# A change to a kernel

A Trainium2 kernel in raw Bass. Each change is traced through the code before it is run; then its result is given, and at the end why.

## The inputs

From the reference program:

~~~python
D_MODEL = 1024
BATCH = 1
SEQ = 512
DEPTH = 2
D_FF = 2816
EPS = 1e-6
FOURIER_GROUPS = 8
FOURIER_GROUP_DIM = 128
FOURIER_WIDTH = FOURIER_GROUPS * FOURIER_GROUP_DIM
DIL_PAIRS = ((128, 1), (512, 4), (2048, 16))
DIL_HEADS_PER_GROUP = 2
DIL_HEAD_DIM = 64
DIL_HEADS = DIL_HEADS_PER_GROUP * len(DIL_PAIRS)
DIL_WIDTH = DIL_HEADS * DIL_HEAD_DIM
DIL_OUT_WIDTH = DIL_HEADS_PER_GROUP * DIL_HEAD_DIM
DIFF_HEADS = 4
DIFF_HEAD_DIM = 64
DIFF_QK_WIDTH = DIFF_HEADS * 2 * DIFF_HEAD_DIM
DIFF_V_DIM = 2 * DIFF_HEAD_DIM
DIFF_V_WIDTH = DIFF_HEADS * DIFF_V_DIM
SUBLN_EPS = 1e-5
Q_BLOCK = 128
IN_WIDTH = FOURIER_WIDTH + 3 * DIL_WIDTH + 2 * DIFF_QK_WIDTH + DIFF_V_WIDTH
N_BRANCHES = 3
NUM_BUCKETS = 32
MAX_DISTANCE = 1024
N_BIAS_HEADS = DIL_HEADS + DIFF_HEADS
NEG_INF = -1e30
DEPTH_2 = 1
MEM_LEN = 256
ATTN_HEADS = 8
ATTN_KV_HEADS = 2
ATTN_HEAD_DIM = 64
ATTN_GROUP = ATTN_HEADS // ATTN_KV_HEADS
WINDOW = 128
ATTN_BLOCK = 128
ROPE_THETA = 10000.0
DN_HEADS = 4
def setup_inputs(seed=0):
    out = dict(first_inputs(seed))
    for name, value in second_inputs(seed + 1).items():
        if name != "x":
            out[name + "_2"] = value
    return out
def setup_inputs(seed=0):
    import zlib
    import numpy as np
    out = dict(_drawn_inputs(seed))
    spreads = {}
    factors = {'b_gate': 7.071,
     'g_dn_out_2': 4.432,
     'attn_sink_2': 8.0,
     'g_mix_post_2': 3.453,
     'g_cross_pre_2': 4.494,
     'g_mem_2': 2.917,
     'g_cross_post_2': 13.168,
     'g_ffn_pre_2': 11.047,
     'g_ffn_post_2': 22.847}
    for name, (base, spread) in spreads.items():
        noise = np.random.default_rng([zlib.crc32(name.encode()), seed]).standard_normal(out[name].shape)
        drawn = base * np.exp(spread * noise) if base else spread * noise
        out[name] = __import__('jax').numpy.asarray(drawn.astype(out[name].dtype))
    for name, factor in factors.items():
        out[name] = (out[name] * factor).astype(out[name].dtype)
    return out
~~~

## The kernel

This version passes the check below. Parts that the changes do not touch are left out, as marked.

~~~python
from contextlib import ExitStack, contextmanager
import numpy as np
import concourse.bass as bass
from concourse import mybir
F32 = mybir.dt.float32
F32R = mybir.dt.float32r
I32 = mybir.dt.int32
ALU = mybir.AluOpType
ACT = mybir.ActivationFunctionType
AX = mybir.AxisListType
ds = bass.ds
P = 128
S = 512
D = 1024
KT = D // P
LAYERS = 2
FF_PARTS = (6, 8, 8)
LANE_JOBS = 454
# ... lines 19 to 26 left out
    def __init__(self, first, carrier=None):
        self.first = first
# ... lines 29 to 31 left out
    def now(self, key):
        value = self.n.get(key, self.first.get(key, 0))
        for reg, per in self.loops:
            if per.get(key, 0):
                value = reg * per[key] + value
        return value
    def up(self, key, by=1):
        self.n[key] = self.n.get(key, self.first.get(key, 0)) + by
        return by
    def next(self, key, by=1):
        self.up(key, by)
        return self.now(key)
# ... lines 44 to 163 left out
        pair = np.stack([weight_jobs(gate[:, cols]), weight_jobs(up[:, cols])], 1)
# ... lines 165 to 167 left out
def build(nc, jobs, x_in, small_in, mem_in, pos_in, rel_in, lam_in, dft_in, hot_in, eye_in,
          window_in, chunk_in, swap_in, rows8_in, out):
    NJ = jobs.shape[0]
    with ExitStack() as ctx:
        def sb(name, shape, dt=F32):
            return ctx.enter_context(nc.sbuf_tensor(name, shape, dt))
        def sem(name):
            return ctx.enter_context(nc.semaphore(name))
# ... lines 176 to 187 left out
        pt = sb("pt", [P, 30, S])
# ... lines 189 to 194 left out
        rows_dram = nc.dram_tensor("rows_dram", (16, S), F32, kind="Internal").ap()
# ... lines 196 to 199 left out
        banks = ctx.enter_context(nc.psum_tensor("ps", [P, 8, S], F32))
        ps = [banks[:, i] for i in range(8)]
        x_in_part = [sem(f"x_in_part{i}") for i in range(4)]
        raw_full = [[sem(f"raw_full{i}_half{half}") for half in range(2)] for i in range(2)]
        hi_done = [sem(f"hi_done{i}") for i in range(2)]
        job_half = [sem(f"job_half{i}") for i in range(2)]
        lo_done = [sem(f"lo_done{i}") for i in range(2)]
        job_done = [sem(f"job_done{i}") for i in range(2)]
        evac = [sem(f"evac{i}") for i in range(2)]
        names = """loaded setup_in mixer_in mem_loaded tile_squared par_ready vec_ready vec_stored tab_full
            silu_done h_done m_hi_done m_ready square_done acc_step u_hi_done u_ready stat_done std_done
            dve_step act_step out_done z_full z_act folded middle_full middle_copied pq_full q_copied y_done vt_full vt_done sc_full sc_free
            max_done exp_done prob_done tr_full tr_copied pv_full pv_copied ut_full ut_copied
            rows_full rows_copied mixw_exp mixw_done shares_stored shares_in oT_done total_done
# ... lines 214 to 220 stand in the diff
         max_done, exp_done, prob_done, tr_full, tr_copied, pv_full, pv_copied, ut_full, ut_copied,
         rows_full, rows_copied, mixw_exp, mixw_done, shares_stored, shares_in, oT_done, total_done,
# ... lines 223 to 229 stand in the diff
        FIRST |= {"lo0": 2, "lo1": 2, "rope_done": 2, "dn_copied": 2, "rows_copied": 2, "z_act": 2, "y_done": 2}
        JOB = {f"{k}{s}": 1 for k in ("job", "evac") for s in range(2)}
# ... lines 232 to 234 left out
        ident = eye[:, 0:P]
# ... lines 236 to 266 left out
        AQ, AK, AV, DQ, DK, DV, AB, DG, AO = 0, 4, 5, 6, 10, 14, 18, 19, 24
# ... lines 268 to 271 left out
        window = tabt[:, 7, 0:3 * P]
# ... lines 273 to 279 stand in the diff
        rs_mem_columns = stats[:, 408:410]
        gcol = stats[:, 96:128].rearrange("p (c r) -> p c r", c=4)
        bcol = stats[:, 128:160].rearrange("p (c r) -> p c r", c=4)
        beg = stats[:, 192:224].rearrange("p (c r) -> p c r", c=4)
        eg = stats[:, 160:192].rearrange("p (c r) -> p c r", c=4)
        decay_ends = [[stats[:, 224 + 8 * d + 16 * i:232 + 8 * d + 16 * i] for i in range(2)] for d in range(2)]
        LANE = [[T[:, i] for i in range(7)], [pt[:, i] for i in range(6)] + [pt[:, 23]]]
        chunk_terms = (chunk_terms0, chunk_terms1)
        chunk_mm, chunk_dve, chunk_act = (chunk_mm0, chunk_mm1), (chunk_dve0, chunk_dve1), (chunk_act0, chunk_act1)
        turned, turn_copied = (turned0, turned1), (turn_copied0, turn_copied1)
        rows_in, decay_done = (rows_in0, rows_in1), (decay_done0, decay_done1)
        cross_full, own_full, own_done = (cross_full0, cross_full1), (own_full0, own_full1), (own_done0, own_done1)
        next_ready, next_full = (next_ready0, next_ready1), (next_full0, next_full1)
        query_state = (query_state0, query_state1)
        weights_ready, values_ready, keys_ready = (weights_ready0, weights_ready1), (values_ready0, values_ready1), (keys_ready0, keys_ready1)
        key_sums, key_scales = stats[:, 16:32], stats[:, 48:64]
        query_scales, query_squares = stats[:, 32:48], stats[:, 64:80]
        g_of, beta_of = [pt[:, 28], pt[:, 29]], [pt[:, AB], T[:, 7]]
        mem_squares = rs[:, :]
        beta_rows = T[0:8, 7]
        g_rows = pt[0:8, AB]
# ... lines 301 to 320 left out
        def four(t):
            return t.rearrange("p (h n) -> p h n", h=4)
        def corner_mask(d, m):
            return chunk[:, (7 * d + m) * P:(7 * d + m) * P + 64]
        CORNERS = (slice(0, 64), slice(64, 128))
        solve_banks = [banks[:, 4 * d:4 * d + 2] for d in range(2)]
        new_at, update_at, turn_at = 0, P, 2 * P
        def lane_bank(d, name):
            return ps[4 * d + ("level", "b2", "b0", "own").index(name)]
        def turn_bank(d, m):
            return lane_bank(d, "b2")[:, turn_at:S] if m < 3 else lane_bank(d, "b0")[:, 0:256]
        def incl_mask(d):
            return chunk[:, (14 + d) * P:(15 + d) * P]
# ... lines 334 to 366 left out
        def _(pool):
            def low(s, half):
                w = half_of(half)
                pool.tensor_tensor(w_lo[:, s, w], raw[:, s, w], w_hi[:, s, w].bitcast(F32), ALU.subtract).then_inc(lo_done[s], 1)
            for s in range(2):
                pool.sem_inc(lo_done[s], 2)
            def jobs_low(first, end):
                with pool.Fori(first, end) as i:
                    for s in range(2):
# ... lines 376 to 400 stand in the diff
                    pool.wait_ge(chunk_mm[d], solved + 11)
                    pool.tensor_tensor(four(LANE[d][0]), pt[:, DV:DV + 4, cs],
                                       bcol[:, ch, 4 * d:4 * d + 4][:, :, None].broadcast_to([P, 4, P]), ALU.mult).then_inc(values_ready[d], 1)
                for d in range(2 if s < 3 else 0):
                    ch = s if d == 0 else 3 - s
                    cs = slice(ch * P, ch * P + P)
# ... lines 407 to 413 stand in the diff
            for s in range(4):
                lane_low(s)
            def add_terms(first, at, tiles):
# ... lines 417 to 426 stand in the diff
            job_low(1, FFN_JOBS // 2)
            jobs_low(FFN_JOBS // 2 + 1, NJ // 2)
            if NJ % 2:
                for half in range(2):
                    pool.wait_ge(hi_done[0], NJ // 2 * 2 + half + 1)
# ... lines 432 to 434 left out
        def _(pe):
# ... lines 436 to 714 left out
            def second():
                ready = (u_ready, c.now("u"))
                c.up("u", 8)
                job(0, u_hi, u_lo, ready=ready)
# ... lines 719 to 725 stand in the diff
                    pe.matmul(ps[2 + i % 2][:, :], swap, pt[:, TILE_OF[i]], start=True, stop=True).then_inc(rope_full, c.up("rope_full"))
                window_attention()
                for s in range(2):
                    pe.wait_ge(evac[s], c.now(f"evac{s}"))
# ... lines 730 to 763 left out
            def window_attention():
# ... lines 765 to 805 left out
                def outputs_turned(f):
                    if f != 1:
                        pe.wait_ge(ut_copied, free + max(f - 1, 0))
                    if f == 0:
                        pe.wait_ge(pv_copied, c.now("pv_copied"))
# ... lines 811 to 816 stand in the diff
                        turn_tile(2 + i % 2, pt[:, DK + i])
                    for f in range(2 * pair, 2 * pair + 2):
                        outputs_turned(f)
            def turn_tile(bank, src):
                pe.wait_ge(dn_copied, c.take("dn_copied") - 1)
                for r in range(4):
# ... lines 823 to 857 stand in the diff
            def head_out(h):
# ... lines 859 to 861 left out
                pe.wait_ge(ut_copied, c.take("ut_copied"))
# ... lines 863 to 865 left out
            def new_part(d, m):
                nt, xc, level = four(LANE[d][0]), LANE[d][2][:, 0:256], lane_bank(d, "level")
# ... lines 868 to 906 left out
            def lane_pe(d, step, stage):
# ... lines 908 to 910 left out
                level, b0, own, b2 = (four(lane_bank(d, n)[:, :]) for n in ("level", "b0", "own", "b2"))
# ... lines 912 to 915 left out
                def keys_by(other, cs):
                    for h in range(4):
                        mm = pe.matmul(own[:, h], pt[:, DK + h, cs], pt[:, other + h, cs], start=True, stop=True)
                    mm.then_inc(own_full[d], c.up(f"own{d}"))
                def turn_next(d):
                    pe.wait_ge(next_ready[d], c.next(f"next{d}"))
# ... lines 922 to 924 left out
                def queries_state(d):
                    at = (step if d == 0 else 3 - step) * P
                    for h in range(4):
                        mm = pe.matmul(four(lane_bank(d, "own")[:, :])[:, h], pt[:, DQ + h, at:at + P], four(LANE[d][6])[:, h], start=True, stop=True)
                    mm.then_inc(query_state[d], c.up(f"qs{d}"))
                if stage == 0 and step == 0:
                    keys_by(DK, cs)
# ... lines 932 to 937 stand in the diff
                    m, half = divmod(stage, 2)
                    if half == 0 and m < 3:
                        ready(2 if m == 1 and step else 1)
                        turn(d, m)
                        if d == 1:
                            for lane in range(2):
                                pe.wait_ge(turn_copied[lane], c.next(f"turn_copied{lane}"))
# ... lines 945 to 1011 left out
            def cross():
                ready = (u_ready, c.now("u"))
                c.up("u", 8)
                def scores(h, q2):
                    if q2 == 0:
                        for s in range(2):
                            pe.wait_ge(evac[s], c.now(f"evac{s}"))
                    pe.wait_ge(sc_free, c.take("sc_free"))
                    for q in range(2):
                        qs = slice((2 * q2 + q) * P, (2 * q2 + q) * P + P)
                        for k in range(2):
                            mm = pe.matmul(ps[2][:, q * 256:q * 256 + 256], pt[:, 2 * h + k, qs], pt[:, 8 + 2 * h + k, 0:256],
                                           start=k == 0, stop=k == 1)
                    mm.then_inc(sc_full, c.up("sc_full"))
                scores(0, 0)
                pe.wait_ge(vm_done, 1)
                for h in range(4):
                    for q2 in range(2):
                        if q2:
                            scores(h, 1)
                        if h < 3:
                            job(q2, m_hi, m_lo)
                        else:
                            part_of_job(q2, u_hi, u_lo, range(6), ready)
                        pe.wait_ge(prob_done, c.next("prob"))
                        pe.wait_ge(tr_copied, c.take("tr_copied"))
                        for q in range(2):
                            for t in range(2):
                                mm = pe.transpose(ps[4][:, t * 256 + q * P:t * 256 + q * P + P], T[:, 0, q * 256 + t * P:q * 256 + t * P + P], ident)
                        mm.then_inc(tr_full, c.up("tr_full"))
                    if h < 3:
                        scores(h + 1, 0)
                    pe.wait_ge(tr_copied, c.now("tr_copied"))
                    pe.wait_ge(pv_copied, c.take("pv_copied"))
                    for f in range(2):
                        for t in range(2):
                            mm = pe.matmul(ps[5 + f][:, :], vm(2 * h + f, t), T[:, 2 + t], start=t == 0, stop=t == 1)
                    mm.then_inc(pv_full, c.up("pv_full"))
                for s in range(2):
                    part_of_job(s, u_hi, u_lo, range(6, KT), ready)
# ... lines 1052 to 1065 left out
        def _(act):
# ... lines 1067 to 1071 left out
            def split(s, half):
                if half == 0:
                    act.wait_ge(raw_full[s][0], c.next(f"raw{s}", 16))
                    act.wait_ge(job_half[s], c.take(f"half{s}"))
                else:
                    act.wait_ge(raw_full[s][1], c.now(f"raw{s}"))
                    act.wait_ge(job_done[s], c.take(f"slot{s}"))
                act.activation(w_hi[:, s, half_of(half)], raw[:, s, half_of(half)], ACT.Copy).then_inc(hi_done[s], 1)
# ... lines 1080 to 1251 left out
                    act.sem_inc(ut_copied, c.up("ut_copied"))
# ... lines 1253 to 1304 left out
            def step(ins):
                ins.then_inc(act_step, c.up("act"))
                act.wait_ge(act_step, c.now("act"))
# ... lines 1308 to 1336 left out
            def second():
                c.up("u", U_BEFORE)
                c.up("acc", ACC_BEFORE)
# ... lines 1340 to 1346 stand in the diff
                skip(0)
# ... lines 1348 to 1414 left out
            def window_attention():
# ... lines 1416 to 1419 left out
                def exps(u):
# ... lines 1421 to 1427 left out
                    act.activation(sink, sink, ACT.Exp).then_inc(exp_done, c.up("exp"))
                def soft_rows():
                    act.wait_ge(row_terms, c.next("terms"))
                    e = ktok[0:8, 0]
                    step(act.activation(e, e, ACT.Exp))
                    act.activation(stats[0:8, 88:89], small[0:8, A_LOG:A_LOG + 1], ACT.Exp)
                    act.activation(e, e, ACT.Ln, bias=ones[0:8, 0:1]).then_inc(row_exps, c.up("exps"))
                exps(0)
# ... lines 1436 to 1441 stand in the diff
                    pump(1 - u % 2)
# ... lines 1443 to 1450 left out
                    if u == 14:
                        act.activation(beta_rows, pt[32:40, AB], ACT.Sigmoid).then_inc(row_exps, c.up("exps"))
                        act.wait_ge(row_exps, c.now("exps"))
                        act.dma_start(rows_dram[8:16], beta_rows).then_inc(rows_stored, 16)
# ... lines 1455 to 1489 stand in the diff
                        for i in range(stage - 1, stage + 1):
                            turned_tile((3, 7)[i % 2], pt[:, DV + i])
# ... lines 1492 to 1494 left out
                    elif (d, s, stage) == (0, 0, 12):
                        act.wait_ge(corners_clear, 2)
                    memory_act(d, s, stage, (0, 2, 3))
                    if stage < SOLVE and stage > 1 and stage % 2 == 0:
# ... lines 1499 to 1505 left out
                        if stage == 2 and s < 3 and (s or d):
                            if s == 0:
                                act.wait_ge(rows_stored, 32)
# ... lines 1509 to 1515 stand in the diff
                        act.wait_ge(chunk_mm[d], c.next(f"mm{d}", 13))
                        ins = act.activation(LANE[d][2], lane_bank(d, "b0")[:, :], ACT.Copy)
                        if s:
                            ins = act.activation(LANE[d][0], lane_bank(d, "level")[:, :], ACT.Copy)
# ... lines 1520 to 1530 stand in the diff
                act.activation(rs_first[:, :], ps[4][:, :], ACT.Sqrt, bias=eps[:, 0:1], scale=1.0 / D).then_inc(std_done, c.up("std"))
                act.wait_ge(row_terms, c.next("terms"))
                act.activation(stats[:, 0:16], stats[:, 0:16], ACT.Sqrt, bias=eps[:, 0:1], scale=1.0 / P).then_inc(row_exps, c.up("exps"))
# ... lines 1534 to 1561 left out
            def cross():
                def values_out(h):
                    act.wait_ge(pv_full, c.next("pv_full"))
                    for f in range(2):
                        act.activation(tile(u_hi, 2 * h + f), ps[5 + f][:, :], ACT.Copy).then_inc(u_hi_done, c.up("u_hi"))
                for h in range(4):
                    pump(1)
                    for q2 in range(2):
                        act.wait_ge(max_done, c.next("max"))
                        for q in range(2):
                            ins = act.activation(T[:, 0, q * 256:q * 256 + 256], ps[2][:, q * 256:q * 256 + 256], ACT.Exp, scale=0.0625,
                                                 bias=stats[:, 48 + q:49 + q], accum_out=stats[:, 52 + q:53 + q])
                        ins.then_inc(exp_done, c.up("exp"))
                        if q2 == 0:
                            if h:
                                values_out(h - 1)
                            if h < 3:
                                pump(0)
                                skip(0)
                                skip(1)
                        act.wait_ge(tr_full, c.next("tr_full"))
                        act.activation(T[:, 2:4, q2 * 256:q2 * 256 + 256], ps[4][:, :].rearrange("p (t n) -> p t n", t=2), ACT.Copy).then_inc(tr_copied, c.up("tr_copied"))
                values_out(3)
# ... lines 1585 to 1612 left out
        def _(dve):
# ... lines 1614 to 1627 left out
            def step(ins):
                ins.then_inc(dve_step, c.up("dve"))
                dve.wait_ge(dve_step, c.now("dve"))
# ... lines 1631 to 1648 left out
            def lower(k, src=None):
                dve.wait_ge(m_hi_done, c.next("m_hi"))
                dve.tensor_tensor(tile(m_lo, k), hf if src is None else src, tile(m_hi, k).bitcast(F32), ALU.subtract).then_inc(m_ready, c.up("m"))
# ... lines 1652 to 1791 left out
                    dve.sem_inc(logits_ready, c.up("logits_ready"))
# ... lines 1793 to 1933 left out
            def second():
# ... lines 1935 to 1972 left out
                for part, n in enumerate(FF_PARTS):
# ... lines 1974 to 1982 left out
                    if part:
                        with c.loop(dve, 4, JOB if part == 1 else {**JOB, "square": 2, "acc": 2}) as i:
                            for s in range(2):
                                dve.wait_ge(job_done[s], c.next(f"job{s}"))
                                dst = tile(pt, i * 2 + s)
                                dve.tensor_tensor(dst, dst, ps[s][:, :], ALU.add).then_inc(evac[s], c.up(f"evac{s}"))
# ... lines 1989 to 1991 left out
                for k in (0, 1, 5, 2, 3, 6, 4, 7):
                    if k in LAST_BY_VECTOR:
                        step(scaled_term(k, 0, "g_ffn_post"))
                        dve.tensor_tensor(x[:, k], x[:, k], pt[:, k], ALU.add).then_inc(own_x_done, 1)
                    else:
# ... lines 1997 to 2003 stand in the diff
                step(dve.tensor_scalar(k, k, ROUND, None, ALU.subtract))
# ... lines 2005 to 2011 left out
            def rotate(i):
                turned_part, tile_of = T[:, 2 + i % 2], pt[:, TILE_OF[i]]
                dve.wait_ge(evac[i % 2], c.now(f"evac{i % 2}"))
                dve.wait_ge(rope_full, c.next("rope_full"))
                step(dve.tensor_tensor(turned_part, ps[2 + i % 2][:, :], sin, ALU.mult))
# ... lines 2017 to 2022 stand in the diff
# ... lines 2023 to 2058 left out
                    dve.tensor_scalar(z, z, 0.0, None, ALU.max).then_inc(row_terms, c.up("terms"))
# ... lines 2060 to 2080 left out
                for u in range(16):
# ... lines 2082 to 2089 left out
                    elif u < 15:
# ... lines 2091 to 2115 stand in the diff
                    dve.wait_ge(conv_silu, i - 1)
                tap = lambda t: small[:, CONV + 5 * i + t:CONV + 5 * i + t + 1]
                step(dve.tensor_scalar(dst, src, tap(2), None, ALU.mult))
                for t in (0, 1, 3, 4):
                    to, frm = (slice(2 - t, S), slice(0, S - 2 + t)) if t < 2 else (slice(0, S + 2 - t), slice(t - 2, S))
                    ins = dve.scalar_tensor_tensor(out=dst[:, to], in0=src[:, frm], scalar=tap(t), in1=dst[:, to], op0=ALU.mult, op1=ALU.add)
                    if t < 4:
                        step(ins)
# ... lines 2124 to 2142 stand in the diff
                for d, chunk_step, stage in lane_stages():
# ... lines 2144 to 2146 left out
                    if (d, chunk_step) == (1, 3) and stage in (6, 8):
                        for lane in range(2):
                            dve.wait_ge(chunk_dve[lane], c.now(f"cd{lane}"))
# ... lines 2150 to 2154 left out
                dve.tensor_tensor(stats[:, 0:16], stats[:, 0:16], query_squares, ALU.mult).then_inc(row_terms, c.up("terms"))
# ... lines 2156 to 2206 left out
            def lane_dve(d, s, stage):
                ch = s if d == 0 else 3 - s
                cs = slice(ch * P, ch * P + P)
                nt, sd, xx, xt, a1, dk, st = (four(t) for t in LANE[d])
                level, b0, own, b2 = (four(lane_bank(d, n)[:, :]) for n in ("level", "b0", "own", "b2"))
# ... lines 2212 to 2214 left out
                def ready(ins):
                    ins.then_inc(chunk_dve[d], c.up(f"cd{d}"))
                first, second = CORNERS[d], CORNERS[1 - d]
# ... lines 2218 to 2231 stand in the diff
                    if half == 0:
                        if m < 6:
                            ready(dve.tensor_tensor(LANE[d][4][:, 0:256].rearrange("p (b t n) -> p b t n", b=2, t=2), corner(new_at),
# ... lines 2235 to 2246 left out
                        ready(dve.tensor_scalar(xt[first, :, second], lane_bank(d, "b2")[first, 0:256].rearrange("p (h n) -> p h n", h=4),
                                                -1.0, None, ALU.mult))
# ... lines 2249 to 2252 left out
                elif stage == STATE:
                    if s:
                        products()
# ... lines 2256 to 2264 stand in the diff
                            if s < 3:
                                first_level(lane)
                                if lane == 0:
                                    state(lane, s)
                        if s < 3:
                            state(1, s)
# ... lines 2271 to 2292 stand in the diff
                dve.wait_ge(next_full[d], c.next(f"turn_next{d}"))
# ... lines 2294 to 2296 left out
                dve.tensor_tensor(xc, corner_mask(0, 6)[:, None, :].broadcast_to([P, 4, 64]), ac, ALU.subtract).then_inc(chunk_dve[d], c.up(f"cd{d}"))
# ... lines 2298 to 2307 left out
            def outputs(d, s):
                ch = s if d == 0 else 3 - s
# ... lines 2310 to 2321 left out
            def cross():
                def values_low(h):
                    for f in range(2):
                        dve.wait_ge(u_hi_done, c.next("u_hi"))
                        dve.tensor_tensor(tile(u_lo, 2 * h + f), ps[5 + f][:, :], tile(u_hi, 2 * h + f).bitcast(F32),
                                          ALU.subtract).then_inc(u_ready, c.up("u"))
                    dve.wait_ge(u_ready, c.now("u"))
                    dve.sem_inc(pv_copied, c.up("pv_copied"))
                for h in range(4):
                    for q2 in range(2):
                        dve.wait_ge(sc_full, c.next("sc_full"))
                        top, share = stats[:, 48:50], stats[:, 56:58]
                        step(dve.tensor_reduce(top, ps[2][:, :].rearrange("p (q n) -> p q n", q=2), AX.X, ALU.max, negate=True))
                        dve.tensor_scalar(top, top, 0.0625, None, ALU.mult).then_inc(max_done, c.up("max"))
                        dve.wait_ge(exp_done, c.next("exp"))
                        dve.sem_inc(sc_free, c.up("sc_free"))
                        step(dve.reciprocal(share, stats[:, 52:54]))
                        p = T[:, 0].rearrange("p (q n) -> p q n", q=2)
                        dve.tensor_tensor(p, p, share[:, :, None].broadcast_to([P, 2, 256]), ALU.mult).then_inc(prob_done, c.up("prob"))
                        if q2 == 0 and h:
                            values_low(h - 1)
                        if h < 3:
                            scaled(q2, pt[:, 2 * h + 2 + q2])
                values_low(3)
# ... lines 2346 to 2386 left out
    heads = w[:, :512].reshape(D, 2, 4, 64).transpose(0, 2, 1, 3).reshape(D, 512)
# ... lines 2388 to 2438 left out
~~~

## The check

Each version is built for the chip and then run in the instruction-level simulator with its race detector on. The run must end, and the outputs must be finite and agree with the reference within bounds. A version can fail by a data race, a semaphore race, a deadlock, NaN or inf, wrong values, a read of memory that it has not written, or a refusal by the build. The simulator fills memory that was never written with NaN and refuses most reads of bytes that still belong to an earlier tile. The race detector takes semaphore waits and drains, with what follows from them, as order. Queue order serves between TensorE's matmuls and transposes, except in the row-tile case below; on another engine it does not order a compute instruction's write after an earlier compute instruction's read, whatever the distance. It also counts as data races, when nothing orders them, two engines on one PSUM bank and 32-partition quadrant, reads included; two matmuls from different row tiles of one tiling mode into one bank and quadrant; and two Pool instructions in which different Q7 cores both read or both write the same 16 partitions, the cores being counted from each operand's start partition. A wait on an engine's compute instruction covers its earlier compute instructions. Most reads of SBUF or PSUM bytes last written under another tensor's name are refused, padding included.

## Change 1, to the kernel above

~~~diff
--- before.py
+++ after.py
@@ -214,7 +214,7 @@
             x_done tab2_in rope_full rope_done conv_done conv_silu rows_step kq_ready bc_full chunk_mm0 chunk_mm1
             gain_squared angles_ready tables_ready tab3_in row_terms row_exps chunk_terms0 chunk_terms1
             chunk_dve0 chunk_dve1 chunk_act0 chunk_act1 turned0 turned1 turn_copied0 turn_copied1 rows_stored rows_in0 rows_in1
-            decay_done0 decay_done1 cross_full0 cross_full1 own_full0 own_full1 own_done0 own_done1 next_ready0 next_ready1 next_full0 next_full1 query_state0 query_state1 weights_ready0 weights_ready1 values_ready0 values_ready1 keys_ready0 keys_ready1 terms_scaled own_x_done queries_squared norms_full corners_clear pool_step dn_full dn_copied vm_done diag_done rs_full inner_loops logits_ready lam_done vec_copied"""
+            decay_done0 decay_done1 cross_full0 cross_full1 own_full0 own_full1 own_done0 own_done1 next_ready0 next_ready1 next_full0 next_full1 query_state0 query_state1 weights_ready0 weights_ready1 values_ready0 values_ready1 keys_ready0 keys_ready1 terms_scaled own_x_done queries_squared columns_ready norms_full corners_clear pool_step dn_full dn_copied vm_done diag_done rs_full inner_loops logits_ready lam_done vec_copied"""
         (loaded, setup_in, mixer_in, mem_loaded, tile_squared, par_ready, vec_ready, vec_stored, tab_full,
          silu_done, h_done, m_hi_done, m_ready, square_done, acc_step, u_hi_done, u_ready, stat_done, std_done,
          dve_step, act_step, out_done, z_full, z_act, folded, middle_full, middle_copied, pq_full, q_copied, y_done, vt_full, vt_done, sc_full, sc_free,
@@ -223,7 +223,7 @@
          x_done, tab2_in, rope_full, rope_done, conv_done, conv_silu, rows_step, kq_ready, bc_full, chunk_mm0, chunk_mm1,
          gain_squared, angles_ready, tables_ready, tab3_in, row_terms, row_exps, chunk_terms0, chunk_terms1,
          chunk_dve0, chunk_dve1, chunk_act0, chunk_act1, turned0, turned1, turn_copied0, turn_copied1, rows_stored, rows_in0, rows_in1,
-         decay_done0, decay_done1, cross_full0, cross_full1, own_full0, own_full1, own_done0, own_done1, next_ready0, next_ready1, next_full0, next_full1, query_state0, query_state1, weights_ready0, weights_ready1, values_ready0, values_ready1, keys_ready0, keys_ready1, terms_scaled, own_x_done, queries_squared, norms_full, corners_clear, pool_step, dn_full, dn_copied, vm_done, diag_done, rs_full, inner_loops, logits_ready, lam_done, vec_copied) = [sem(n) for n in names.split()]
+         decay_done0, decay_done1, cross_full0, cross_full1, own_full0, own_full1, own_done0, own_done1, next_ready0, next_ready1, next_full0, next_full1, query_state0, query_state1, weights_ready0, weights_ready1, values_ready0, values_ready1, keys_ready0, keys_ready1, terms_scaled, own_x_done, queries_squared, columns_ready, norms_full, corners_clear, pool_step, dn_full, dn_copied, vm_done, diag_done, rs_full, inner_loops, logits_ready, lam_done, vec_copied) = [sem(n) for n in names.split()]
         FIRST = {k + str(i): 1 for k in ("job", "slot", "half", "evac") for i in range(2)}
         FIRST |= {k: 1 for k in ("q_copied", "vt_done", "sc_free", "tr_copied", "pv_copied",
                                  "ut_copied", "oT_done")}
@@ -273,7 +273,6 @@
         swap = tabt[:, 8, 0:P]
         ktok = tabt[:, 0:4]
         chunk = tabt[:, 4:8].rearrange("p a n -> p (a n)")
-        rows8 = pt[0:8, 28:30].rearrange("p a n -> p (a n)")
         neg_sink = stats[:, 400:408]
         std_columns, rs_columns = stats[:, 392:396], stats[:, 396:400]
         rs_rows = ps[2]
@@ -376,25 +375,38 @@
                         for half in range(2):
                             pool.wait_ge(hi_done[s], i * 2 + (half + 1))
                             low(s, half)
+            def job_low(s, i):
+                for half in range(2):
+                    pool.wait_ge(hi_done[s], i * 2 + half + 1)
+                    low(s, half)
             def lane_decays(d, s):
-                dk, g_row, ends = four(LANE[d][5]), four(g_of[d]), decay_ends[d][(s + 1) % 2]
-                ch, last = s + 1 if d == 0 else 2 - s, P - 1 if d == 0 else 0
+                dk, g_row, ends = four(LANE[d][5]), four(g_of[d]), decay_ends[d][s % 2]
+                ch, last = s if d == 0 else 3 - s, P - 1 if d == 0 else 0
                 g = gcol[:, ch, 4 * d:4 * d + 4]
-                pool.wait_ge(own_done[d], s + 1)
-                pool.wait_ge(rows_in[d], 32 * s + 32)
+                if s:
+                    pool.wait_ge(own_done[d], s)
+                    pool.wait_ge(rows_in[d], 32 * s + 32)
+                else:
+                    pool.wait_ge(columns_ready, 1)
+                    pool.wait_ge(tab3_in, 16)
+                    pool.wait_ge(rows_in[d], 16)
                 pool.tensor_tensor(ends[:, 0:4], g_row[:, :, last], g, ALU.subtract)
                 pool.tensor_copy(ends[:, 4:8], g_row[:, :, last])
                 pool.tensor_tensor(dk, g_row, g[:, :, None].broadcast_to([P, 4, P]), ALU.subtract).then_inc(pool_step, 1)
                 pool.wait_ge(pool_step, 2 * s + d + 1)
                 pool.tensor_tensor(dk, dk, incl_mask(d)[:, None, :].broadcast_to([P, 4, P]), ALU.add).then_inc(chunk_terms[d], 1)
+            def lane_rows(s):
+                for d in range(2):
+                    lane_decays(d, s)
+                for d in range(2):
+                    pool.wait_ge(decay_done[d], s + 1)
+                    if not s:
+                        pool.wait_ge(rows_in[d], 32)
+                    pool.tensor_tensor(beta_of[d], beta_of[d], LANE[d][5], ALU.mult).then_inc(weights_ready[d], 1)
             def lane_low(s):
                 solved = 15 * s - (1 if s else 0)
                 if s < 3:
-                    for d in range(2):
-                        lane_decays(d, s)
-                    for d in range(2):
-                        pool.wait_ge(decay_done[d], s + 2)
-                        pool.tensor_tensor(beta_of[d], beta_of[d], LANE[d][5], ALU.mult).then_inc(weights_ready[d], 1)
+                    lane_rows(s + 1)
                 for d in range(2):
                     ch = s if d == 0 else 3 - s
                     cs = slice(ch * P, ch * P + P)
@@ -407,7 +419,10 @@
                     pool.wait_ge(chunk_mm[d], solved + 13)
                     pool.tensor_tensor(four(LANE[d][4]), ktok[:, :, cs],
                                        decay_ends[d][s % 2][:, 0:4][:, :, None].broadcast_to([P, 4, P]), ALU.mult).then_inc(keys_ready[d], 1)
-            jobs_low(0, LANE_JOBS // 2)
+            jobs_low(0, LANE_JOBS // 2 - 1)
+            job_low(0, LANE_JOBS // 2 - 1)
+            lane_rows(0)
+            job_low(1, LANE_JOBS // 2 - 1)
             for d in range(2):
                 pool.wait_ge(chunk_mm[d], 1)
                 pool.memset(LANE[d][3], 0.0).then_inc(corners_clear, 1)
@@ -417,10 +432,6 @@
                 for n, k in enumerate(tiles):
                     pool.wait_ge(terms_scaled, first + n + 1)
                     pool.tensor_tensor(x[:, k], x[:, k], pt[:, at + k], ALU.add).then_inc(x_done, 1)
-            def job_low(s, i):
-                for half in range(2):
-                    pool.wait_ge(hi_done[s], i * 2 + half + 1)
-                    low(s, half)
             jobs_low(LANE_JOBS // 2, FFN_JOBS // 2)
             job_low(0, FFN_JOBS // 2)
             add_terms(0, 8, range(KT))
@@ -719,7 +730,7 @@
                 statistic()
                 job(1, u_hi, u_lo)
                 job(0, u_hi, u_lo)
-                pe.wait_ge(tab2_in, 64)
+                pe.wait_ge(tab2_in, 48)
                 for i in range(5):
                     job((i + 1) % 2, u_hi, u_lo)
                     pe.wait_ge(rope_done, c.take("rope_done") - 1)
@@ -811,6 +822,13 @@
                     for r in range(4):
                         mm = pe.transpose(ps[7 - f % 2][:, r * P:r * P + P], pt[:, AO + r, f * P:f * P + P], ident)
                     mm.then_inc(ut_full, c.up("ut_full"))
+                pe.wait_ge(rows_step, 1)
+                pe.wait_ge(row_exps, 2)
+                for r in range(4):
+                    pe.transpose(ps[4][:, r * 8:r * 8 + 8], g_rows[:, r * P:r * P + P], ident[0:8, 0:8])
+                for r in range(4):
+                    mm = pe.transpose(ps[4][:, 32 + r * 8:40 + r * 8], beta_rows[:, r * P:r * P + P], ident[0:8, 0:8])
+                mm.then_inc(bc_full, 1)
                 pe.wait_ge(conv_silu, DN_TILES)
                 for pair in range(2):
                     for i in range(2 * pair, 2 * pair + 2):
@@ -823,35 +841,14 @@
                     mm = pe.transpose(ps[bank][:, r * P:r * P + P], src[:, r * P:r * P + P], ident)
                 mm.then_inc(dn_full, c.up("dn_full"))
             def delta_net():
-                pe.wait_ge(rows_step, 1)
-                pe.wait_ge(row_exps, 2)
-                for r in range(4):
-                    pe.transpose(ps[4][:, r * 8:r * 8 + 8], g_rows[:, r * P:r * P + P], ident[0:8, 0:8])
-                for r in range(4):
-                    mm = pe.transpose(ps[4][:, 32 + r * 8:40 + r * 8], beta_rows[:, r * P:r * P + P], ident[0:8, 0:8])
-                mm.then_inc(bc_full, 1)
                 for h in range(4):
                     pe.wait_ge(queries_squared, h + 1)
                     for r in range(4):
                         mm = pe.matmul(ps[5][:, 4 * r + h:4 * r + h + 1], T[:, h, r * P:r * P + P], ones[:, 0:1], start=True, stop=True)
                 mm.then_inc(norms_full, 1)
-                def cross(d, heads):
-                    cs = slice(0, P) if d == 0 else slice(3 * P, 4 * P)
-                    for h in heads:
-                        row = rows8[:, (4 * d + h) * P:(4 * d + h) * P + P]
-                        pe.matmul(four(lane_bank(d, "b0")[:, :])[:, h], row, g_rows[:, cs], start=True, stop=True)
-                        mm = pe.matmul(four(lane_bank(d, "b2")[:, :])[:, h], row, beta_rows[:, cs], start=True, stop=True)
-                    if heads[-1] == 3:
-                        mm.then_inc(cross_full[d], c.up(f"cross{d}"))
-                pe.wait_ge(evac[1], c.now("evac1"))
-                pe.wait_ge(dn_copied, c.now("dn_copied"))
-                cross(0, range(4))
-                pe.wait_ge(ut_copied, c.now("ut_copied"))
-                pe.wait_ge(row_exps, 4)
                 for i in range(4):
                     pe.wait_ge(kq_ready, c.next("kq"))
-                    turn_tile((7, 3)[i % 2], ktok[:, i])
-                    cross(1, (i,))
+                    turn_tile(2 + i % 2, ktok[:, i])
                 pe.wait_ge(dn_copied, c.now("dn_copied"))
                 for d, step, stage in lane_stages():
                     lane_pe(d, step, stage)
@@ -932,6 +929,7 @@
                 elif stage == 1 and step == 0:
                     turn_next(d)
                     if d == 1:
+                        pe.wait_ge(row_exps, 5)
                         for i in range(2):
                             turn_tile((3, 7)[i], pt[:, DV + i])
                 elif 1 < stage < SOLVE:
@@ -1340,7 +1338,6 @@
                 act.dma_start(window, window_in).then_inc(tab2_in, 16)
                 act.dma_start(swap, swap_in).then_inc(tab2_in, 16)
                 act.dma_start(pos_i, bass.AP(pos_in.tensor, 0, [[0, P], [1, S]])).then_inc(tab2_in, 16)
-                act.dma_start(rows8, rows8_in).then_inc(tab2_in, 16)
                 c.up("x", KT)
                 deviation(eps_column=2)
                 pump(0)
@@ -1436,6 +1433,9 @@
                 exps(1)
                 for u in range(16):
                     n = window_keys(u % 4)
+                    if u == 15:
+                        act.wait_ge(rows_step, 1)
+                        act.dma_start(rows_dram[0:8], g_rows).then_inc(rows_stored, 16)
                     act.wait_ge(tr_full, c.next("tr_full"))
                     act.activation(T[:, 4, 0:n], ps[4][:, 0:n], ACT.Copy)
                     act.activation(T[:, 5, 0:n], ps[6][:, 0:n], ACT.Copy).then_inc(tr_copied, c.up("tr_copied"))
@@ -1455,35 +1455,44 @@
                     if u < 14:
                         exps(u + 2)
                 c.up("pv_full", 16)
-                act.wait_ge(rows_step, 1)
+                act.dma_start(chunk, chunk_in).then_inc(tab3_in, 16)
+                act.wait_ge(rows_stored, 32)
+                for d in range(2):
+                    load_row(d, 0, 0, g_of[d])
                 for pair in range(2):
                     for i in range(2 * pair, 2 * pair + 2):
                         turned_tile(2 + i % 2, ktok[:, i])
                     for f in range(2 * pair, 2 * pair + 2):
                         act.wait_ge(ut_full, c.next("ut_full"))
-                        if f == 0:
-                            act.dma_start(chunk, chunk_in).then_inc(tab3_in, 16)
                         act.activation(tile(m_hi, f), ps[7 - f % 2][:, :], ACT.Copy).then_inc(m_hi_done, c.up("m_hi"))
+                    if pair == 0:
+                        act.wait_ge(bc_full, 1)
+                        for d in range(2):
+                            load_row(d, 0, 8, beta_of[d])
                 c.up("m", 4)
+            def load_row(d, s, first, to):
+                after = (s if d == 0 else 3 - s) * P
+                act.dma_start(four(to), bass.AP(rows_dram.tensor, (first + 4 * d) * S + after, [[0, P], [S, 4], [1, P]])).then_inc(rows_in[d], 16)
+            def exponentials(d, s):
+                ends = decay_ends[d][s % 2]
+                act.wait_ge(chunk_terms[d], c.next(f"terms{d}"))
+                act.activation(LANE[d][5], LANE[d][5], ACT.Exp)
+                act.activation(ends, ends, ACT.Exp).then_inc(decay_done[d], c.up(f"decay{d}"))
             def turned_tile(bank, dst):
                 act.wait_ge(dn_full, c.next("dn_full"))
                 act.activation(dst, ps[bank][:, :], ACT.Copy).then_inc(dn_copied, c.up("dn_copied"))
             def delta_net():
                 for h in range(4):
                     act.activation(T[:, h], pt[:, DQ + h], ACT.Square).then_inc(queries_squared, 1)
-                act.dma_start(rows_dram[0:8], g_rows).then_inc(rows_stored, 16)
+                for d in range(2):
+                    exponentials(d, 0)
+                act.activation(eg, gcol, ACT.Exp).then_inc(row_exps, c.up("exps"))
                 act.wait_ge(row_terms, c.next("terms"))
                 act.activation(key_sums, key_sums, ACT.Sqrt, bias=eps[:, 0:1]).then_inc(row_exps, c.up("exps"))
+                for i in range(4):
+                    turned_tile(2 + i % 2, pt[:, DK + i])
                 act.wait_ge(norms_full, 1)
                 act.activation(query_scales, ps[5][:, 0:16], ACT.Sqrt, bias=eps[:, 0:1]).then_inc(row_exps, c.up("exps"))
-                act.wait_ge(row_terms, c.next("terms"))
-                act.activation(eg, gcol, ACT.Exp).then_inc(row_exps, c.up("exps"))
-                for i in range(4):
-                    turned_tile((7, 3)[i % 2], pt[:, DK + i])
-                def load_rows(d, s):
-                    after = (s if d == 0 else 3 - s) * P
-                    for first, to in ((0, g_of[d]), (8, beta_of[d])):
-                        act.dma_start(four(to), bass.AP(rows_dram.tensor, (first + 4 * d) * S + after, [[0, P], [S, 4], [1, P]])).then_inc(rows_in[d], 16)
                 for d, s, stage in lane_stages():
                     input_act(d, s, stage)
                     if (d, s) == (1, 0) and stage in (1, 3):
@@ -1509,7 +1518,8 @@
                             for lane in range(2):
                                 act.wait_ge(next_ready[lane], s + 1)
                             for lane in ((d,) if s else (0, 1)):
-                                load_rows(lane, s + 1)
+                                load_row(lane, s + 1, 0, g_of[lane])
+                                load_row(lane, s + 1, 8, beta_of[lane])
                         if (d, s) == (1, 3) and stage < 10:
                             act.activation(pt[:, DG + stage // 2 - 1], pt[:, DG + stage // 2 - 1], ACT.Silu)
                     elif stage == SOLVE:
@@ -1520,11 +1530,8 @@
                         ins.then_inc(chunk_act[d], c.up(f"ca{d}"))
                         c.up(f"mm{d}", 2 if s else 1)
                     memory_act(d, s, stage, (4,))
-                    if (s == 0 and stage == 0) or (s < 3 and stage == 10):
-                        ends = decay_ends[d][(s + (stage > 0)) % 2]
-                        act.wait_ge(chunk_terms[d], c.next(f"terms{d}"))
-                        act.activation(LANE[d][5], LANE[d][5], ACT.Exp)
-                        act.activation(ends, ends, ACT.Exp).then_inc(decay_done[d], c.up(f"decay{d}"))
+                    if s < 3 and stage == 10:
+                        exponentials(d, s + 1)
                 act.wait_ge(stat_done, c.next("stat"))
                 act.activation(rs[:, 0:258], ps[5][:, 0:258], ACT.Sqrt, bias=eps[:, 0:1], scale=1.0 / D).then_inc(std_done, c.up("std"))
                 act.wait_ge(stat_done, c.next("stat"))
@@ -1997,7 +2004,7 @@
                         scaled_term(k, 0, "g_ffn_post").then_inc(terms_scaled, 1)
             def angles():
                 ang, k, a, b = T[:, 0], T[:, 1], T[:, 2], T[:, 3]
-                dve.wait_ge(tab2_in, 64)
+                dve.wait_ge(tab2_in, 48)
                 step(dve.tensor_copy(ang, pos_i))
                 step(dve.tensor_scalar(ang, ang, small[:, INV_FREQ:INV_FREQ + 1], None, ALU.mult))
                 step(dve.tensor_scalar(k, ang, float(1 / (2 * np.pi)), ROUND, ALU.mult, ALU.add))
@@ -2017,6 +2024,10 @@
                 step(dve.tensor_tensor(tile_of, tile_of, cos, ALU.mult))
                 dve.tensor_tensor(tile_of, tile_of, turned_part, ALU.add).then_inc(rope_done, c.up("rope_done"))
                 dve.wait_ge(rope_done, c.now("rope_done"))
+            def lower_turned(f):
+                lower(f, ps[7 - f % 2][:, :])
+                dve.wait_ge(m_ready, c.now("m"))
+                dve.sem_inc(ut_copied, 1)
             def window_attention():
                 step(dve.tensor_scalar(neg_sink, small[:, SINK:SINK + 8], -1.0, None, ALU.mult))
                 dve.wait_ge(vt_full, c.next("vt_full"))
@@ -2091,25 +2102,19 @@
                         (row_logits, first_rows, last_rows)[u - DN_TILES]()
                     outputs(u)
                 scaled(1, pt[:, 23])
-                def lower_turned(f):
-                    lower(f, ps[7 - f % 2][:, :])
-                    dve.wait_ge(m_ready, c.now("m"))
-                    dve.sem_inc(ut_copied, 1)
                 def key_squares(i):
                     dve.wait_ge(dn_copied, c.next("dn_copied"))
                     step(dve.tensor_tensor(T[:, 6], ktok[:, i], ktok[:, i], ALU.mult))
                     step(dve.tensor_reduce(key_sums[:, 4 * i:4 * i + 4], four(T[:, 6]), AX.X, ALU.add))
+                dve.wait_ge(bc_full, 1)
+                dve.tensor_copy(gcol.rearrange("p c r -> p (c r)"), ps[4][:, 0:32])
+                dve.tensor_copy(bcol.rearrange("p c r -> p (c r)"), ps[4][:, 32:64]).then_inc(columns_ready, 1)
                 key_squares(0)
                 lower_turned(0)
                 lower_turned(1)
                 for i in range(1, 4):
                     key_squares(i)
                 dve.sem_inc(row_terms, c.up("terms"))
-                dve.wait_ge(bc_full, 1)
-                dve.tensor_copy(gcol.rearrange("p c r -> p (c r)"), ps[4][:, 0:32]).then_inc(row_terms, c.up("terms"))
-                step(dve.tensor_copy(bcol.rearrange("p c r -> p (c r)"), ps[4][:, 32:64]))
-                lower_turned(2)
-                lower_turned(3)
             def convolution(i):
                 src, dst = pt[:, DQ + i], T[:, 6 + i % 2]
                 if i >= 2:
@@ -2124,19 +2129,15 @@
                 ins.then_inc(conv_done, c.up("conv_done"))
             def delta_net():
                 c.up("dn_copied", 8)
+                c.next("exps")
                 dve.wait_ge(row_exps, c.next("exps"))
                 step(dve.reciprocal(key_scales, key_sums))
                 for i in range(4):
                     t = four(ktok[:, i])
                     dve.tensor_tensor(t, t, key_scales[:, 4 * i:4 * i + 4, None].broadcast_to([P, 4, P]), ALU.mult).then_inc(kq_ready, c.up("kq"))
-                dve.wait_ge(row_exps, c.next("exps"))
-                step(dve.reciprocal(query_scales, query_scales))
-                step(dve.tensor_scalar(query_scales, query_scales, float(P ** -0.5), None, ALU.mult))
-                step(dve.tensor_tensor(query_squares, query_scales, query_scales, ALU.mult))
-                dve.wait_ge(row_exps, c.next("exps"))
-                dve.tensor_tensor(beg, eg, bcol, ALU.mult).then_inc(rows_step, c.up("rows_step"))
-                dve.wait_ge(rows_step, c.now("rows_step"))
-                dve.wait_ge(tab3_in, 16)
+                dve.tensor_tensor(beg, eg, bcol, ALU.mult)
+                for f in range(2, 4):
+                    lower_turned(f)
                 def output_squares(r):
                     step(dve.tensor_tensor(T[:, 7], pt[:, AO + r], pt[:, AO + r], ALU.mult))
                     step(dve.tensor_reduce(stats[:, 4 * r:4 * r + 4], four(T[:, 7]), AX.X, ALU.add))
@@ -2218,14 +2219,15 @@
                 corner = lambda at: solve_banks[d][:, :, at:at + P].rearrange("p b (t n) -> p b t n", t=2)
                 if stage == 0:
                     if s == 0:
-                        if d == 0:
-                            for lane in range(2):
-                                dve.wait_ge(cross_full[lane], c.next(f"cross{lane}"))
-                                decays(lane, 0, four(lane_bank(lane, "b0")[:, :]))
-                        next_matrix(d, b2)
+                        first_matrix(d, s, nt, own)
                 elif stage == 1:
                     if s == 0:
                         first_level(d)
+                        if d == 1:
+                            dve.wait_ge(row_exps, c.next("exps"))
+                            step(dve.reciprocal(query_scales, query_scales))
+                            step(dve.tensor_scalar(query_scales, query_scales, float(P ** -0.5), None, ALU.mult))
+                            step(dve.tensor_tensor(query_squares, query_scales, query_scales, ALU.mult))
                 elif stage < SOLVE:
                     m, half = divmod(stage, 2)
                     products()
@@ -2256,9 +2258,7 @@
                         ready(dve.tensor_tensor(xx, xx, b2, ALU.subtract))
                 else:
                     if s < 3:
-                        dve.wait_ge(own_full[d], c.next(f"own{d}"))
-                        dve.wait_ge(weights_ready[d], s + 1)
-                        dve.tensor_tensor(nt, own, four(beta_of[d]), ALU.mult).then_inc(next_ready[d], c.up(f"next{d}"))
+                        first_matrix(d, s + 1, nt, own)
                     if d == 1:
                         for lane in range(2):
                             dve.wait_ge(chunk_mm[lane], c.next(f"mm{lane}"))
@@ -2271,22 +2271,10 @@
                         else:
                             outputs(0, s)
                             outputs(1, s)
-            def decays(d, s, g_row):
-                g, dk = gcol[:, s if d == 0 else 3 - s, 4 * d:4 * d + 4], four(LANE[d][5])
-                ends, last = decay_ends[d][s % 2], P - 1 if d == 0 else 0
-                dve.wait_ge(chunk_dve[d], c.now(f"cd{d}"))
-                dve.tensor_tensor(ends[:, 0:4], g_row[:, :, last], g, ALU.subtract)
-                dve.tensor_copy(ends[:, 4:8], g_row[:, :, last])
-                for h in range(4):
-                    ins = dve.scalar_tensor_tensor(out=dk[:, h], in0=g_row[:, h], scalar=g[:, h:h + 1], in1=incl_mask(d),
-                                                   op0=ALU.subtract, op1=ALU.add)
-                ins.then_inc(chunk_terms[d], c.up(f"terms{d}"))
-            def next_matrix(d, beta):
-                nt, dk, own = four(LANE[d][0]), four(LANE[d][5]), four(lane_bank(d, "own")[:, :])
+            def first_matrix(d, s, nt, own):
                 dve.wait_ge(own_full[d], c.next(f"own{d}"))
-                dve.wait_ge(decay_done[d], c.next(f"decay{d}"))
-                step(dve.tensor_tensor(nt, own, dk, ALU.mult))
-                dve.tensor_tensor(nt, nt, beta, ALU.mult).then_inc(next_ready[d], c.up(f"next{d}"))
+                dve.wait_ge(weights_ready[d], s + 1)
+                dve.tensor_tensor(nt, own, four(beta_of[d]), ALU.mult).then_inc(next_ready[d], c.up(f"next{d}"))
             def first_level(d):
                 xc, ac = (LANE[d][i][:, 0:256].rearrange("p (h n) -> p h n", h=4) for i in (2, 4))
                 level = four(lane_bank(d, "level")[:, :])
~~~

### Trace

1. The hunks in order.
 - Names: semaphore `columns_ready` is added. `rows8` over `pt[0:8, 28:30]` goes.
 - Pool: `lane_decays` is reindexed, and `lane_rows(0)` sits between the lows of jobs 452 and 453. It has new waits on `columns_ready`, `tab3_in` and `rows_in[d] >= 16`.
 - PE: `tab2_in` goes from 64 to 48. The `g_rows`/`beta_rows` transposes into ps[4] move earlier. `cross` goes with its waits on `evac[1]`, `dn_copied`, `ut_copied` and `row_exps 4`. `turn_tile` of `ktok` uses banks 2 and 3. A wait on `row_exps 5` is added.
 - ACT: the `g_rows` store moves to u = 15, the chunk load moves earlier, and row loads for chunk 0 are added. `load_row` is split into g and beta. `exponentials(d, 0)` comes early, with `eg` before the square roots.
 - DVE: `gcol`/`bcol` copies come earlier, `lower_turned(2)` and `(3)` come later, and `first_matrix` replaces `decays` and `next_matrix`.

2. `tab2_in`. The `rows8` DMA was one of four increments of 16. Without it window, swap and positions remain, total 48. Both waits ask for 48, the full sum. This closes.

3. Are `g_rows` and `beta_rows` read before being overwritten? `g_rows` is `pt[0:8, AB]`, and `beta_of[0]` is `pt[:, AB]`. ACT stores g at u = 15 after `rows_step >= 1`, then `act.wait_ge(rows_stored, 32)` covers both 16s, g and beta. It then waits `bc_full` 1, which covers the PE transposes of both. Only then does it load beta into `pt[:, AB]` and `T[:, 7]`. The sigmoid read of `pt[32:40, AB]` was covered by ACT's own `row_exps` wait at u = 14. Closed by `act.wait_ge(bc_full, 1)`.

4. ps[4] for the early transposes. It last held probability transposes, copied by ACT at u = 15 into `T[:, 4]`, with `T[:, 5]` signalled by `tr_copied`. PE needs that copy for the value matmuls of u = 15; those lines are left out. `row_exps 2` alone comes from u = 14. DVE reads ps[4] after `bc_full`. No fault shows in the printed lines.

5. The chunk load covers `tabt[:, 4:8]`, the window mask included. It formerly followed `ut_full` for f = 0; now it follows ACT's loop. ACT's `tr_full` wait at u = 15 implies PE's transposes of that unit, which need DVE's masked probabilities. The mask's reads in the printed flow are over. Consumers: Pool waits `tab3_in 16`, and DVE gets it through `weights_ready`. Closes.

6. Pool counts. For s = 0, the `pool_step` waits are 1 for d = 0 and 2 for d = 1; for s = 1, 3 and 4; for s = 3, 7 and 8. `decay_done` is waited at s + 1: 1, 2, 3, 4. ACT gives one from `exponentials(d, 0)` and three at stage 10. `own_done[d] >= s` for s >= 1 equals the old s + 1 with the old index. `decay_ends` slot s % 2 matches `lane_low`'s `decay_ends[d][s % 2]`. The counts close.

7. Could Pool and ACT block each other? ACT waits for `chunk_terms` at the head of `delta_net`; Pool must have passed job 452. The last window pump is `pump(1 - 15 % 2)`, slot 0, which fits 452. Job 453 would be pumped afterwards, and Pool reaches it after `decay_done` and `rows_in 32`, neither needing it. No cycle is visible.

8. The `rows_in[d]` counts for chunk 0. ACT runs `load_row(d, 0, 0, g_of[d])` for both lanes, each with `.then_inc(rows_in[d], 16)`. It then copies turned tiles, waits `dn_full`, `ut_full` and `bc_full`, and issues `load_row(d, 0, 8, beta_of[d])`, again `.then_inc(rows_in[d], 16)`. Is the g load complete when the beta load is issued? The waits between are on PE semaphores, and PE waits for `rows_step`, `row_exps`, `conv_silu`, `pv_copied`, `ut_copied` and `dn_copied`. None is raised by anything that waited on `rows_in`. So both DMAs of a lane can be in flight.

9. Pool's wait is `pool.wait_ge(rows_in[d], 16)`, after `columns_ready` and `tab3_in`. `columns_ready` follows `bc_full`, which is also the event that lets ACT issue beta. With both in flight, 8 increments from g and 8 from beta satisfy 16. The Trainium skill's "DMA: Bandwidth & Descriptors" says completion is not FIFO per issuing engine, and that two in-flight DMAs sharing one semaphore can satisfy a wait before the first has landed. Pool then reads `g_row[:, :, last]` and the whole `g_row` with g's bytes not ordered. Does another wait cover g? `tab3_in` belongs to the chunk DMA, and `rows_stored` to the earlier stores. Neither orders it. In later chunks the wait is 32 * s + 32, the total of all loads issued so far, so those are sound. Only the 16 is ambiguous: a semaphore race.

10. `row_exps` order: soft rows 1, sigmoid 2, `eg` 3, key roots 4, query roots 5. DVE skips one with `c.next("exps")` and waits for key roots, then five at lane 1 stage 1. PE's 5 covers ACT's read of ps[5]. `beg` reads `eg` behind the wait at 4. Counts agree. `bcol` is written by DVE itself, and the later `m_ready` waits cover that write.

11. Banks 6 and 7. `outputs_turned(2)` fills ps[7] and `(3)` fills ps[6]. DVE reads them in `lower_turned(2)` and `(3)`, now after the four `kq_ready` increments. PE's removed `pe.wait_ge(ut_copied, ...)` formerly covered this. Lane 1's `keys_by(DK, cs)` at stage 0 writes lane 1's "own", ps[7]. PE's printed waits, `kq_ready` 4 and `dn_copied`, do not follow the lowering. If lane 0's stage 1 comes first, `next_ready[0]` orders it, since `first_matrix` follows the lowerings. The order of `lane_stages` and the head of `lane_pe` are left out, so this stays a possible data race.

12. New early writes into lane tiles. `LANE[0][5]` is `T[:, 5]`, read by PE's window value matmuls; Pool waits `columns_ready`, behind `bc_full`, behind those in PE order. `LANE[1][5]` is `pt[:, 5]`, the attention V tile, read by the same matmuls. In `second`, before the lanes, `pt[:, 28:30]` held only `rows8`. Operands are all SBUF for Pool and legal.

13. Weighing. The `rows_in >= 16` wait is ambiguous on the printed lines, whatever the schedule, and is reached before the lanes start. The ps[7] overlap depends on unseen stage order and comes later. The forecast is a semaphore race on `rows_in`, with a PSUM conflict as second candidate.

Verdict before the run: it fails with a semaphore race (chance of passing: 17 in 100).

### Result

The version failed with a semaphore race.

~~~text
SemaphoreRace: Pool (I-161) waits for semaphore $197 rows_in0 >= 16, which can be met by Activation (I-10320) (incremented it to 16) and also by Activation (I-10331) (incremented it to 32): on hardware the wait may pass after either.
~~~

## Trying a fix

Steps 8 and 9 found this: `rows_in0 >= 16` on Pool admits Activation's g load (16) or beta load (32). ACT must see 16 on both lanes before loading beta. Step 11's lost `ut_copied` wait is restored too, since DVE's `lower_turned(2)` and `(3)` now read ps[7] and ps[6] later.

~~~diff
--- before.py
+++ after.py
@@ -850,4 +850,5 @@
                     pe.wait_ge(kq_ready, c.next("kq"))
                     turn_tile(2 + i % 2, ktok[:, i])
+                pe.wait_ge(ut_copied, c.now("ut_copied"))
                 pe.wait_ge(dn_copied, c.now("dn_copied"))
                 for d, step, stage in lane_stages():
@@ -1469,4 +1470,5 @@
                         act.wait_ge(bc_full, 1)
                         for d in range(2):
+                            act.wait_ge(rows_in[d], 16)
                             load_row(d, 0, 8, beta_of[d])
                 c.up("m", 4)
~~~

Each beta increment now follows all 16 increments of its lane's g load, so Pool's 16 means g and its 32 means both. The ACT wait needs only a DMA already issued. PE's restored wait needs lowerings that DVE reaches without any lane stage, so no cycle is visible. The count rests on `c.now`, used there before. The risk left is another bank or tile overlap through left-out lines, such as the removed `evac[1]` wait. Chance of passing: 73 in 100.

The patched version passed the check.

The run confirms the patched version by simulator and race detector; it was not run on a chip. The ACT wait cures the `rows_in` race and gives up the overlap of a lane's two chunk 0 loads. "ACT must see 16 on both lanes before loading beta" is too strong: the loop runs `act.wait_ge(rows_in[d], 16)` for one lane, then loads that lane's beta. The `ut_copied` hunk was not tested alone, and whether it is needed turns on the order of `lane_stages` and the head of `lane_pe`, which are left out; it may add more order than needed.

## Why change 1 failed

The deciding rule is on the Trainium skill's DMA page: with two DMAs in flight on one semaphore, a partial count can be met before the first has landed. Before the change chunk 0's rows came from the PE matmuls of `cross`, and Pool's waits were for `32 * s + 32`, the total issued by then. A run on a chip could go wrong: Pool could read g bytes not yet landed and form wrong decays. How often that would happen is not run.

The trace in hindsight. The forecast was right, by the cause reported. Step 9 decided it, on step 8's finding that no wait between the two loads depends on `rows_in`; both hold. Recounted: `tab2_in` 48; `pool_step` 1 and 2, 3 and 4, 7 and 8; the later `rows_in` total 32 * s + 32; lane 1's "own" bank is ps[7]. Steps 4, 5, 11 and 12 lean on left-out lines; step 12's claim that `pt[:, 28:30]` held only `rows8` is not fully printed. The first result settles the `rows_in` doubt. Step 11's ps[7] overlap was not run to a verdict: the patched version adds a `ut_copied` wait there, and no run had the ACT wait without it.

To carry over. When the first of two DMAs sharing a semaphore gets its own smaller wait, check that the second is ordered after that wait, or after the first has landed. Either order is enough; with neither, the partial count does not show that the first has landed.
